# A change to a kernel

A Trainium2 kernel in Tile. Each change is traced through the code before it is run; then its result is given, and at the end why.

## The inputs

From the reference program:

~~~python
D_MODEL = 1024
BATCH = 1
SEQ = 512
DEPTH = 2
GRID_W = 64
CTX_LEN = 256
N_MIXERS = 2
N_A = (DEPTH + 1) // 2
N_B = DEPTH // 2
MLA_HEADS = 8
QK_NOPE = 128
QK_ROPE = 64
V_DIM = 128
QK_DIM = QK_NOPE + QK_ROPE
Q_LORA = 384
KV_LORA = 256
ROPE_THETA = 10000.0
Q_BLOCK = 128
GM_CHUNK = 128
GM_GROUPS = 8
GM_HALF = 2 * D_MODEL
GM_GROUP_DIM = GM_HALF // GM_GROUPS
FFN_HIDDEN = 4 * D_MODEL
N_MOD = 6
EPS = 1e-6
kernel_name = "hybrid_mla_gmlp_prefix_dit"
_drawn_inputs = setup_inputs
def setup_inputs(seed: int = 0) -> dict:
    key = jax.random.key(seed)
    ks = jax.random.split(key, 32)
    D = D_MODEL
    def nrm(k, shape, scale):
        return jax.random.normal(k, shape, jnp.float32) * scale
    def gain(k, shape):
        return 1.0 + 0.05 * jax.random.normal(k, shape, jnp.float32)
    return {
        "x": nrm(ks[0], (BATCH, SEQ, D), 1.0),
        "c": nrm(ks[1], (BATCH, D), 1.0),
        "ctx": nrm(ks[2], (BATCH, CTX_LEN, D), 1.0),
        "c_ctx": nrm(ks[3], (D,), 1.0),
        "ada_w": nrm(ks[4], (DEPTH, D, N_MOD * D), 0.5 * D ** -0.5),
        "ada_b": nrm(ks[5], (DEPTH, N_MOD * D), 0.01),
        "norm_mix_g": gain(ks[6], (DEPTH, D)),
        "norm_ffn_g": gain(ks[7], (DEPTH, D)),
        "mla_wq_a": nrm(ks[8], (N_A, D, Q_LORA), D ** -0.5),
        "mla_q_a_norm": gain(ks[9], (N_A, Q_LORA)),
        "mla_wq_b": nrm(ks[10], (N_A, Q_LORA, MLA_HEADS * QK_DIM), Q_LORA ** -0.5),
        "mla_wkv_a": nrm(ks[11], (N_A, D, KV_LORA + QK_ROPE), D ** -0.5),
        "mla_kv_a_norm": gain(ks[12], (N_A, KV_LORA)),
        "mla_wkv_b": nrm(ks[13], (N_A, KV_LORA, MLA_HEADS * (QK_NOPE + V_DIM)), KV_LORA ** -0.5),
        "mla_q_norm": gain(ks[14], (N_A, QK_DIM)),
        "mla_k_norm": gain(ks[15], (N_A, QK_DIM)),
        "mla_wo": nrm(ks[16], (N_A, MLA_HEADS * V_DIM, D), (MLA_HEADS * V_DIM) ** -0.5),
        "gm_w_in": nrm(ks[17], (N_B, D, 2 * GM_HALF), D ** -0.5),
        "gm_ln_g": gain(ks[18], (N_B, GM_HALF)),
        "gm_ln_b": nrm(ks[19], (N_B, GM_HALF), 0.02),
        "gm_ws": nrm(ks[20], (N_B, GM_GROUPS, GM_CHUNK, GM_CHUNK), GM_CHUNK ** -0.5),
        "gm_bs": gain(ks[21], (N_B, GM_GROUPS, GM_CHUNK)),
        "gm_w_out": nrm(ks[22], (N_B, GM_HALF, D), GM_HALF ** -0.5),
        "ffn_w1": nrm(ks[23], (DEPTH, D, FFN_HIDDEN), D ** -0.5),
        "ffn_w2": nrm(ks[24], (DEPTH, FFN_HIDDEN, D), FFN_HIDDEN ** -0.5),
    }
def setup_inputs(seed=0):
    import zlib
    import numpy as np
    out = dict(_drawn_inputs(seed))
    spreads = {}
    factors = {'ctx': 5.172,
     'norm_mix_g': 3.273,
     'mla_q_a_norm': 8.0,
     'mla_kv_a_norm': 8.0,
     'mla_q_norm': 8.0,
     'mla_k_norm': 8.0,
     'gm_ln_g': 5.787,
     'gm_ln_b': 25.782,
     'gm_bs': 5.685,
     'norm_ffn_g': 4.388}
    for name, (base, spread) in spreads.items():
        noise = np.random.default_rng([zlib.crc32(name.encode()), seed]).standard_normal(out[name].shape)
        drawn = base * np.exp(spread * noise) if base else spread * noise
        out[name] = __import__('jax').numpy.asarray(drawn.astype(out[name].dtype))
    for name, factor in factors.items():
        out[name] = (out[name] * factor).astype(out[name].dtype)
    return out
~~~

## The kernel

This version passes the check below. Parts that the changes do not touch are left out, as marked.

~~~python
from contextlib import ExitStack, contextmanager
from types import SimpleNamespace
import concourse.bass as bass
import concourse.tile as tile
from concourse import mybir
from concourse.masks import make_identity
from concourse._compat import with_exitstack
F32 = mybir.dt.float32
F32R = mybir.dt.float32r
BF16 = mybir.dt.bfloat16
AF = mybir.ActivationFunctionType
ALU = mybir.AluOpType
AX = mybir.AxisListType
P = 128
D = 1024
KT = D // P
SEQ = 512
CTX = 256
TOK = CTX + SEQ
NT = TOK // P
NL = SEQ // P
HEADS = 8
NOPE = 128
ROPE = 64
QK = NOPE + ROPE
QL = 384
KVL = 256
EPS = 1e-6
NP, WP = 1, 14
SP = 1, 255, 255
QD, KV = 2, 2
GT = 1, 5, 1, 5
XA, UB, NB, WA = 4, 3, (2, 2), 3
OL = 300
TICK, TICKN = 8, 2
OPN = [(1, 1, 1, 1), (0, 1, 1, 2), (0, 0, 4)]
PM, PS, PT, OB, BG, RB, DIRECT = 2, 1, 3, 4, 400, 4, 0
@with_exitstack
def hybrid_dit_kernel(
    ctx: ExitStack, tc: tile.TileContext,
    x, c, cx, c_ctx, ada_w, ada_b, norm_mix_g, norm_ffn_g,
    wq_a, q_a_norm, wq_b, wkv_a, kv_a_norm, wkv_b, q_norm, k_norm, wo,
    gm_w_in, gm_ln_g, gm_ln_b, gm_ws, gm_bs, gm_w_out, ffn_w1, ffn_w2,
    rope_cos, rope_sin, out,
):
    nc = tc.nc
    PE, ACT, DVE, POOL = nc.tensor, nc.scalar, nc.vector, nc.gpsimd
    SBUF, PSUM = bass.MemoryType.SB, bass.MemoryType.PSUM
    def pool(stack, name, bufs=1, space=SBUF, side="left"):
        return stack.enter_context(tc.tile_pool(name=name, bufs=bufs, space=space, side=side, reuse_waits="tile"))
    @contextmanager
    def later(offset):
        with tc.high_priority(offset=-offset):
            yield
    per = pool(ctx, "per")
    raws = pool(ctx, "raws")
    def split(src, hi, lo, scale=None, eng=DVE):
        if scale is None:
            ACT.copy(out=hi, in_=src)
            eng.tensor_tensor(out=lo, in0=src, in1=hi.bitcast(F32), op=ALU.subtract)
        else:
            ACT.activation(out=hi, in_=src, func=AF.Copy, scale=scale)
            DVE.scalar_tensor_tensor(out=lo, in0=src, scalar=scale, in1=hi.bitcast(F32),
                                     op0=ALU.mult, op1=ALU.subtract)
    def mm3(o, wh, wl, mh, ml, start, stop):
        PE.matmul(o, lhsT=wh, rhs=mh, start=start, stop=False)
        PE.matmul(o, lhsT=wh, rhs=ml, start=False, stop=False)
        PE.matmul(o, lhsT=wl, rhs=mh, start=False, stop=stop)
    class Weights:
        def __init__(self, wp, size, n):
            self.wp, self.size, self.n = wp, size, n
        def load(self, w, k0, nk, c0, n, name):
            r = raws.tile([P, D], F32, tag="wr", bufs=RB, name=name + "r")
            r = r[:, :nk * n].rearrange("p (k n) -> p k n", k=nk)
            nc.sync.dma_start(out=r, in_=w[k0 * P:(k0 + nk) * P, c0:c0 + n].rearrange("(k p) n -> p k n", p=P))
            return r
        def __call__(self, w, k0, nk, c0, n, name, eng=DVE, after=()):
            bg_state["calls"] = bg_state.get("calls", 0) + 1
            for _ in range(TICKN if bg_state["calls"] > TICK else 0):
                tick()
            r = self.load(w, k0, nk, c0, n, name)
            hi = self.wp.tile([P, self.size], F32R, tag="wh", bufs=self.n, name=name + "h")
            lo = self.wp.tile([P, self.size], F32R, tag="wl", bufs=self.n, name=name + "l")
            hi = hi[:, :nk * n].rearrange("p (k n) -> p k n", k=nk)
            lo = lo[:, :nk * n].rearrange("p (k n) -> p k n", k=nk)
            with ExitStack() as es:
                for ins in after:
                    es.enter_context(tc.issue_after(ins))
                split(r, hi, lo, eng=eng)
            return hi, lo
    ident = per.tile([P, P], F32, name="ident")
    make_identity(nc, ident)
    ones = per.tile([P, P], F32, name="ones")
    POOL.memset(ones, 1.0)
    mhalf = per.tile([P, 16], F32, name="mhalf")
    POOL.memset(mhalf, -0.5)
    def rsq(o, in_, scale, eps, tmp):
        DVE.tensor_scalar(out=tmp, in0=in_, scalar1=scale, scalar2=eps, op0=ALU.mult, op1=ALU.add)
        POOL.tensor_tensor(out=o, in0=tmp, in1=mhalf[:, :o.shape[-1]], op=ALU.pow)
    xT = per.tile([P, KT, SEQ], F32, name="xT")
    cols = per.tile([P, 87], F32, name="cols")
    adab = per.tile([P, 96], F32, name="adab")
    mod = per.tile([P, 2, 6, KT], F32, name="mod")
    sil = per.tile([P, KT, 2], F32, name="sil")
    c4 = per.tile([P, KT, 4], F32R, name="c4")
    sel = per.tile([4, 2], F32, name="sel")
    am = per.tile([P, KT, 2], F32, name="am")
    bm = per.tile([P, KT, 2], F32, name="bm")
    gqk = per.tile([P, 1], F32, name="gqk")
    rb0 = per.tile([P, SEQ // 2], F32, name="rb0")
    nst = per.tile([P, 2, 2, 2, 2, 2], F32, name="nst")
    G_MIX, G_FFN, G_QA, G_KVA, G_LN, B_LN = 16, 32, 48, 51, 55, 71
    DVE.tensor_tensor(out=sel, in0=ident[:4, 0:2], in1=ident[:4, 2:4], op=ALU.add)
    bg_state = {}
    def ada_steps():
        order = [(0, 2), (0, 3), (0, 4), (0, 5), (1, 0), (1, 1), (1, 2), (1, 3), (1, 4), (1, 5)]
        for l, ch in order:
            acc = bg_state["sb"].tile([P, D], F32, tag="ada_acc", bufs=1, name=f"acc{l}{ch}")
            for k in range(KT):
                r = bg_state["sb"].tile([P, D], F32, tag="ada_r", bufs=2, name=f"adr{l}{ch}{k}")
                nc.gpsimd.dma_start(out=r, in_=ada_w[l][k * P:(k + 1) * P, ch * D:(ch + 1) * D])
                if l == 1:
                    if k == 0:
                        DVE.tensor_scalar(out=acc, in0=r, scalar1=sil[:, 0, 0:1], scalar2=None, op0=ALU.mult)
                    else:
                        DVE.scalar_tensor_tensor(out=acc, in0=r, scalar=sil[:, k, 0:1], in1=acc, op0=ALU.mult, op1=ALU.add)
                else:
                    for hf in (slice(0, D // 2), slice(D // 2, D)):
                        POOL.tensor_tensor(out=(acc if k == 0 else r)[:, hf], in0=r[:, hf],
                                           in1=sil[:, k, 0:1].to_broadcast([P, D // 2]), op=ALU.mult)
                        if k:
                            POOL.tensor_tensor(out=acc[:, hf], in0=acc[:, hf], in1=r[:, hf], op=ALU.add)
                if k < KT - 1:
                    yield
            o = bg_state["pt"](f"adr_o{l}{ch}")
            for b in range(KT):
                PE.matmul(o[:, b:b + 1], lhsT=acc[:, b * P:(b + 1) * P], rhs=ones[:, :1], start=True, stop=True)
            i = (l * 6 + ch) * KT
            DVE.tensor_tensor(out=mod[:, l, ch, :], in0=o[:, :KT], in1=adab[:, i:i + KT], op=ALU.add)
            if ch in (1, 4):
                g = (G_MIX if ch == 1 else G_FFN) + l * KT
                DVE.scalar_tensor_tensor(out=mod[:, l, ch, :], in0=mod[:, l, ch, :], scalar=1.0, in1=cols[:, g:g + KT],
                                         op0=ALU.add, op1=ALU.mult)
            yield
    ada = ada_steps()
    bg_state.update(left=80, keep=48)
    def ada_step(n=1):
        for _ in range(n):
            if bg_state["left"] > bg_state["keep"]:
                bg_state["left"] -= 1
                with later(BG):
                    if "after" in bg_state:
                        with tc.issue_after(bg_state["after"]):
                            next(ada)
                    else:
                        next(ada)
    def tick():
        if bg_state.get("tick"):
            ada_step()
    att = ExitStack()
    ap_ = pool(att, "att")
    ckv_h = ap_.tile([P, 2, TOK], F32R, name="ckv_h")
    ckv_l = ap_.tile([P, 2, TOK], F32R, name="ckv_l")
    cq_h = ap_.tile([P, 3, SEQ], F32R, name="cq_h")
    cq_l = ap_.tile([P, 3, SEQ], F32R, name="cq_l")
    rh = ap_.tile([P, TOK], F32R, name="rh")
    rl = ap_.tile([ROPE, TOK], F32R, name="rl")
    epk = ap_.tile([P, NT], F32, name="epk")
    cosT = ap_.tile([P, NT, ROPE], F32, name="cosT")
    sinT = ap_.tile([P, NT, ROPE], F32, name="sinT")
    gq_b = ap_.tile([P, ROPE], F32, name="gq_b")
    gk_b = ap_.tile([P, ROPE], F32, name="gk_b")
    junk = ap_.tile([P, 384], BF16, name="junk")
    def rope(eng, o, v, n, rep, tmp, t0):
        def tab(T):
            return T[:, t0:t0 + n, :].unsqueeze(2).to_broadcast([P, n, rep, ROPE])
        eng.tensor_tensor(out=o, in0=v, in1=tab(cosT), op=ALU.mult)
        for a in range(4):
            b = a ^ 1
            eng.tensor_tensor(out=tmp[:, :, :, a * 16:a * 16 + 16], in0=v[:, :, :, b * 16:b * 16 + 16],
                              in1=tab(sinT)[:, :, :, a * 16:a * 16 + 16], op=ALU.mult)
        eng.tensor_tensor(out=o, in0=o, in1=tmp, op=ALU.add)
    at = SimpleNamespace()
    Ks, Vs, Qs, Os = {}, {}, {}, {}
    HALF_T = SEQ // 2
    rkd = pool(ctx, "rkd", space=bass.MemoryType.DRAM).tile([HEADS, TOK], F32, name="rkd")
    def kv_proj(h):
        wh, wl = at.W(wkv_b, 0, 2, h * 256, 256, f"wkb{h}")
        vh = at.hp.tile([P, NT, P], F32R, tag="vh", bufs=3, name=f"vh{h}")
        vl = at.hp.tile([P, NT, P], F32R, tag="vl", bufs=3, name=f"vl{h}")
        kh = at.hp.tile([P, TOK], F32R, tag="kh", bufs=2, name=f"kh{h}")
        kl = at.hp.tile([P, TOK], F32R, tag="kl", bufs=2, name=f"kl{h}")
        rk = at.hp.tile([P, TOK], F32, tag="rk", bufs=2, name=f"rk{h}")
        Ks[h], Vs[h] = (kh, kl, rk), (vh, vl)
        st = at.hp.tile([P, 3, NT], F32, tag="st", bufs=2, name=f"st{h}")
        T = None
        for u in range(3):
# ... lines 198 to 203 left out
            kn = at.hp.tile([P, 2, NOPE], F32, tag="kn", bufs=2, name=f"kn{h}{u}")
# ... lines 205 to 208 left out
            if u != 1:
                T = at.pt(f"kt{h}{u}")
# ... lines 211 to 217 left out
        DVE.scalar_tensor_tensor(out=st[:, 1, :], in0=st[:, 0, :], scalar=1.0 / QK, in1=epk, op0=ALU.mult, op1=ALU.add)
        POOL.tensor_tensor(out=st[:, 2, :], in0=st[:, 1, :], in1=mhalf[:, :NT], op=ALU.pow)
# ... lines 220 to 222 left out
    def q_proj(p):
        ws = [at.W(wq_b, k, 1, p * 384, 384, f"wqb{p}{k}") for k in range(3)]
        qh = at.hq.tile([P, 2, SEQ], F32R, tag="qh", bufs=2, name=f"qh{p}")
        ql = at.hq.tile([P, 2, SEQ], F32R, tag="ql", bufs=2, name=f"ql{p}")
        sq = [at.hq.tile([P, SEQ], F32R, tag="sq", bufs=4, name=f"sq{p}{h}") for h in range(2)]
        rq = at.hq.tile([P, NL, 2, 3], F32, tag="rq", bufs=2, name=f"rq{p}")
        Qs[p] = (qh, ql, sq, rq)
        for u in range(2):
            T = at.pt(f"qt{p}{u}").rearrange("p (h n) -> p h n", h=2)
            qg = at.hq.tile([P, 2, 2, ROPE], F32, tag="qg", bufs=1, name=f"qg{p}{u}")
            qp = at.hq.tile([P, 2, 2, ROPE], F32, tag="qp", bufs=1, name=f"qp{p}{u}")
            qtm = at.hq.tile([P, 2, 2, ROPE], F32, tag="qtm", bufs=1, name=f"qtm{p}{u}")
            for j in range(2):
# ... lines 236 to 242 left out
                qn = at.hq.tile([P, 2, NOPE], F32, tag="qn", bufs=2, name=f"qn{p}{t}")
# ... lines 244 to 253 left out
            qs = at.hq.tile([P, 2, 2, 2, ROPE], F32R, tag="qs", bufs=1, name=f"qs{p}{u}")
            split(qp, qs[:, :, :, 0, :], qs[:, :, :, 1, :])
            T = at.pt(f"qrt{p}{u}")
# ... lines 257 to 262 left out
            us = slice(2 * u, 2 * u + 2)
            DVE.tensor_scalar(out=rq[:, us, :, 1], in0=rq[:, us, :, 0], scalar1=QK * EPS, scalar2=None, op0=ALU.add)
            POOL.tensor_tensor(out=rq[:, us, :, 2], in0=rq[:, us, :, 1],
                               in1=mhalf[:, :4].rearrange("p (t h) -> p t h", h=2), op=ALU.pow)
            yield
    def drain(g, n=100):
        for _ in range(n):
            if next(g, "end") == "end":
                break
    nka = KVL + ROPE
    with ExitStack() as ini_stack:
        ini = pool(ini_stack, "ini")
        ps = pool(ini_stack, "ps0", space=PSUM)
        bst_ = ExitStack()
        inb = pool(bst_, "inb", side="right")
        W = Weights(inb, 1024, 4)
        def pt(name):
            return ps.tile([P, 512], F32, tag="t", bufs=2, name=name)
        def pa(name):
            return ps.tile([P, 512], F32, tag="a", bufs=6, name=name)
        crow = inb.tile([16, P], F32, name="crow")
        nc.sync.dma_start(out=crow[0:8, :], in_=c.rearrange("l (k p) -> (l k) p", p=P))
        nc.sync.dma_start(out=crow[8:16, :], in_=c_ctx.rearrange("(k p) -> k p", p=P))
        rows = inb.tile([71, P], F32, name="rows")
        r0 = 0
        for v in (norm_mix_g, norm_ffn_g, q_a_norm, kv_a_norm,
                  q_norm[:, :NOPE], k_norm[:, :NOPE], gm_ln_g, gm_ln_b):
            vv = v.rearrange("l (k p) -> (l k) p", p=P) if v.shape[1] > P else v
            n = vv.shape[0]
            nc.scalar.dma_start(out=rows[r0:r0 + n, :], in_=vv)
            r0 += n
        arows = inb.tile([96, P], F32, name="arows")
        nc.scalar.dma_start(out=arows, in_=ada_b.rearrange("l (k p) -> (l k) p", p=P))
        t0 = pt("t_c")
        PE.transpose(t0[:, :16], crow, ident[:16, :16])
        ACT.activation(out=sil.rearrange("p k j -> p j k"), in_=t0[:, :16].rearrange("p (j k) -> p j k", j=2), func=AF.Silu)
        split(sil, c4[:, :, 0:2], c4[:, :, 2:4])
        t1 = pt("t_cols")
        PE.transpose(t1[:, 16:87], rows, ident[:71, :71])
        DVE.tensor_copy(out=cols[:, 16:87], in_=t1[:, 16:87])
        t2 = pt("t_adab")
        PE.transpose(t2[:, :96], arows, ident[:96, :96])
        DVE.tensor_copy(out=adab, in_=t2[:, :96])
        DVE.tensor_tensor(out=gqk, in0=cols[:, 53:54], in1=cols[:, 54:55], op=ALU.mult)
        hh = [ini.tile([P, SEQ], F32R, name=f"hh{k}") for k in range(KT)]
        hl = [ini.tile([P, SEQ], F32R, name=f"hl{k}") for k in range(KT)]
        rsb = inb.tile([P, TOK], F32, name="rsb")
        xcT = inb.tile([P, KT, CTX], F32, name="xcT")
        def ada_quarter(q):
# ... lines 312 to 320 left out
            else:
                row = inb.tile([4, 2, 256], F32, name="adrow", bufs=2)
# ... lines 323 to 338 left out
            def bc(x):
                return x.unsqueeze(2).to_broadcast([P, 2, 2])
# ... lines 341 to 344 left out
        with ExitStack() as xstack:
            xp = pool(xstack, "xp")
            xn = [xp.tile([P, D], F32, name=f"xn{t}") for t in range(NT)]
# ... lines 348 to 352 left out
            ss6 = inb.tile([P, NT], F32, name="ss6")
            rs6 = inb.tile([P, NT], F32, name="rs6")
            rst = inb.tile([P, NT], F32, name="rst")
            for t in range(NT):
                xj = inb.tile([P, D], BF16, tag="xa", bufs=2, name=f"xj{t}")
# ... lines 358 to 373 left out
        rp = [pa("rp0"), pa("rp1")]
# ... lines 375 to 377 left out
        DVE.tensor_copy(out=rsb[:, :CTX], in_=rp[0][:, :CTX])
        DVE.tensor_copy(out=rsb[:, CTX:], in_=rp[1])
        def make_h(k):
            xa = inb.tile([P, TOK], F32, tag="xa", bufs=2, name=f"xa{k}")
            ch = inb.tile([P, CTX], F32R, name="ch", bufs=2)
            cl = inb.tile([P, CTX], F32R, name="cl", bufs=2)
            for j, src, sl, o_h, o_l in ((1, xcT[:, k, :], slice(0, CTX), ch, cl),
                                         (0, xT[:, k, :], slice(CTX, TOK), hh[k], hl[k])):
                A, B = am[:, k, j:j + 1], bm[:, k, j:j + 1]
                DVE.scalar_tensor_tensor(out=xa[:, sl], in0=src, scalar=A, in1=rsb[:, sl], op0=ALU.mult, op1=ALU.mult)
                ACT.activation(out=o_h, in_=xa[:, sl], func=AF.Identity, bias=B)
                DVE.scalar_tensor_tensor(out=o_l, in0=xa[:, sl], scalar=B, in1=o_h.bitcast(F32),
                                         op0=ALU.add, op1=ALU.subtract)
            return ch, cl
        kva = None
        for k in range(KT):
# ... lines 394 to 400 left out
            for t in range(NT):
                a_h, a_l = (ch, cl) if t < 2 else (hh[k], hl[k])
                s = bass.ts(t if t < 2 else t - 2, P)
                mm3(kva[t][:, :nka], a_h[:, s], a_l[:, s], wkh[:, k % 2, :], wkl[:, k % 2, :], k == 0, k == KT - 1)
        wqp = pool(ini_stack, "wqp")
        wqa_h = wqp.tile([P, KT, QL], F32R, name="wqa_h")
        wqa_l = wqp.tile([P, KT, QL], F32R, name="wqa_l")
        for k in range(0, KT, 2):
            r = W.load(wq_a, k, 2, 0, QL, f"wqa{k}")
            split(r, wqa_h[:, k:k + 2, :], wqa_l[:, k:k + 2, :], eng=POOL if SP[2] >> k & 1 else DVE)
        nc.sync.dma_start(out=cosT, in_=rope_cos.rearrange("(t p) r -> p t r", p=P))
        nc.sync.dma_start(out=sinT, in_=rope_sin.rearrange("(t p) r -> p t r", p=P))
        nc.sync.dma_start(out=gq_b, in_=q_norm[:, NOPE:].to_broadcast([P, ROPE]))
        nc.sync.dma_start(out=gk_b, in_=k_norm[:, NOPE:].to_broadcast([P, ROPE]))
        bst_.close()
        hst = ExitStack()
        hp = pool(hst, "hp", side="right")
        W = Weights(hp, 512, WA)
        at.hp, at.W, at.pt, at.pm = hp, W, pt, pa
        kg = hp.tile([P, NT, ROPE], F32, tag="th", bufs=2, name="kg")
        kpe = hp.tile([P, NT, 2, ROPE], F32, tag="rk", bufs=2, name="kpe")
        for t in range(NT):
            st = ini.tile([P, 4], F32, name="kst", bufs=4)
            ACT.activation(out=junk[:, :KVL], in_=kva[t][:, :KVL], func=AF.Square, accum_out=st[:, 0:1])
            ACT.activation(out=junk[:, :ROPE], in_=kva[t][:, KVL:nka], func=AF.Square, accum_out=st[:, 1:2])
            rsq(st[:, 2:3], st[:, 0:1], 1.0 / KVL, EPS, st[:, 3:4])
            DVE.tensor_scalar(out=epk[:, t:t + 1], in0=st[:, 1:2], scalar1=1.0 / QK, scalar2=EPS, op0=ALU.mult, op1=ALU.add)
            ck = wqp.tile([P, QL], F32, tag="ck", name="ck", bufs=3)[:, :KVL]
            DVE.tensor_scalar(out=ck, in0=kva[t][:, :KVL], scalar1=st[:, 2:3], scalar2=None, op0=ALU.mult)
            DVE.tensor_tensor(out=kg[:, t, :], in0=kva[t][:, KVL:nka], in1=gk_b, op=ALU.mult)
            o = pt(f"ckt{t}")
            for j in range(2):
                PE.transpose(o[:, j * P:(j + 1) * P], ck[:, j * P:(j + 1) * P], ident)
            for j in range(2):
                s = slice(t * P, (t + 1) * P)
                split(o[:, j * P:(j + 1) * P], ckv_h[:, j, s], ckv_l[:, j, s], cols[:, G_KVA + j:G_KVA + j + 1])
        cqs = {}
        def latent_q(t):
            o = pa(f"cqt{t}")
            for j in range(3):
                PE.transpose(o[:, j * P:(j + 1) * P], cqs[t][:, j * P:(j + 1) * P], ident)
            for j in range(3):
                s = slice(t * P, (t + 1) * P)
                split(o[:, j * P:(j + 1) * P], cq_h[:, j, s], cq_l[:, j, s], cols[:, G_QA + j:G_QA + j + 1])
        kv0 = kv_proj(0)
        for t in range(NL):
# ... lines 447 to 452 left out
            st = ini.tile([P, 4], F32, name="qst", bufs=4)
            ACT.activation(out=junk[:, :QL], in_=o[:, :QL], func=AF.Square, accum_out=st[:, 0:1])
            rsq(st[:, 2:3], st[:, 0:1], 1.0 / QL, EPS, st[:, 3:4])
            cqs[t] = wqp.tile([P, QL], F32, tag="ck", name="cq", bufs=3)
            DVE.tensor_scalar(out=cqs[t], in0=o[:, :QL], scalar1=st[:, 2:3], scalar2=None, op0=ALU.mult)
        for t in range(NL - QD, NL):
            if t >= KV:
                drain(kv0, 1)
            latent_q(t)
        ktmp = hp.tile([P, NT, ROPE], F32, tag="th", bufs=2, name="ktmp")
        rope(DVE, kpe[:, :, 0:1, :], kg.unsqueeze(2), NT, 1, ktmp.unsqueeze(2), 0)
        DVE.tensor_copy(out=kpe[:, :, 1, :], in_=kpe[:, :, 0, :])
        for u in range(2):
            o = pt(f"krt{u}")
            for j in range(3):
                PE.transpose(o[:, j * P:(j + 1) * P], kpe[:, 3 * u + j, :, :].rearrange("p a r -> p (a r)"), ident)
            s = slice(u * 384, (u + 1) * 384)
            ACT.copy(out=rh[:, s], in_=o[:, :384])
            DVE.tensor_tensor(out=rl[:, s], in0=o[:ROPE, :384], in1=rh[:ROPE, s].bitcast(F32), op=ALU.subtract)
        drain(kv0);
    class Norm:
        def __init__(self, l, ch, sb, name, eng=None):
            self.eng, self.hi, self.lo = eng, {}, {}
            self.l, self.ch, self.sb, self.name = l, ch, sb, name
            self.acc, self.st, self.rb, self.h = [None, None], [None, None], [None, None], []
        def work(self, i, name):
            return per.tile([P, HALF_T], F32, tag=("nacc", "nsq")[i], bufs=NB[i], name=name)
        def add(self, k, half):
            name = self.name
            src = xT[:, k, half * HALF_T:(half + 1) * HALF_T]
            if self.acc[half] is None:
                self.acc[half] = self.work(0, f"{name}acc{half}")
                ACT.activation(out=self.acc[half], in_=src, func=AF.Square)
            else:
                q = self.work(1, f"{name}q{half}{k}")
                ACT.activation(out=q, in_=src, func=AF.Square)
                (self.eng or DVE).tensor_tensor(out=self.acc[half], in0=self.acc[half], in1=q, op=ALU.add)
        def stats(self, half, pt):
            sp = pt(f"{self.name}ss{half}")
            for t in range(2):
                PE.matmul(sp[:, t:t + 1], lhsT=self.acc[half][:, t * P:(t + 1) * P], rhs=ones[:, :1], start=True, stop=True)
            self.st[half] = nst[:, self.l, self.ch // 3, half]
            rsq(self.st[half][:, 1, :], sp[:, :2], 1.0 / D, EPS, self.st[half][:, 0, :])
        def spread(self, half, pt):
            self.rb[half] = pt(f"{self.name}rb{half}")[:, :HALF_T]
            for t in range(2):
                PE.matmul(self.rb[half][:, t * P:(t + 1) * P], lhsT=self.st[half][:, 1, t:t + 1].to_broadcast([P, P]),
                          rhs=ident, start=True, stop=True)
        def apply(self, half, pt):
            sb, name, l, ch = self.sb, self.name, self.l, self.ch
            if not self.h:
                self.h = [(sb.tile([P, SEQ], F32R, tag="hh", bufs=KT, name=f"{name}hh{k}"),
                           sb.tile([P, SEQ], F32R, tag="hl", bufs=KT, name=f"{name}hl{k}")) for k in range(KT)]
# ... lines 506 to 508 left out
            for k in range(KT):
                A, B = mod[:, l, ch + 1, k:k + 1], mod[:, l, ch, k:k + 1]
                xa = sb.tile([P, HALF_T], F32, tag="xa", bufs=XA, name=f"{name}xa{half}{k}")
                h_h, h_l = self.h[k]
                DVE.scalar_tensor_tensor(out=xa, in0=xT[:, k, s], scalar=A, in1=self.rb[half], op0=ALU.mult, op1=ALU.mult)
                self.hi[half, k] = ACT.activation(out=h_h[:, s], in_=xa, func=AF.Identity, bias=B).ins
                ins = DVE.scalar_tensor_tensor(out=h_l[:, s], in0=xa, scalar=B, in1=h_h[:, s].bitcast(F32),
                                               op0=ALU.add, op1=ALU.subtract)
                self.lo[half, k] = ins.ins
    def halves():
        return [(i, slice(i * HALF_T, (i + 1) * HALF_T)) for i in range(2)]
    def residual(l, ch, d, o, s):
        DVE.scalar_tensor_tensor(out=xT[:, d, s], in0=o, scalar=mod[:, l, ch, d:d + 1], in1=xT[:, d, s],
                                 op0=ALU.mult, op1=ALU.add)
    with hst as st_:
        hq = pool(st_, "hq")
        ps = pool(st_, "ps1", space=PSUM)
        def pt(name):
            return ps.tile([P, 512], F32, tag="t", bufs=PT, name=name)
        bg_state.update(pt=pt, sb=hp)
        def pm(name):
            return ps.tile([P, 512], F32, tag="m", bufs=PM, name=name)
        at.hq, at.pt, at.pm = hq, pt, pm
        Pr = {}
        def scores(h, half):
# ... lines 534 to 537 left out
            for t in (2 * half, 2 * half + 1):
                s = slice(t * P, (t + 1) * P)
                S = ps.tile([P, 2, 512], F32, tag="s", bufs=PS, name=f"s{h}{t}")
                ops = [(qh[:, i, s], kh), (qh[:, i, s], kl), (ql[:, i, s], kh), (sq[i][:, s], rh), (sq[i][:ROPE, s], rl)]
                for m, (a, b) in enumerate(ops):
                    for n in range(2):
                        PE.matmul(S[:, n, :384], lhsT=a, rhs=b[:, n * 384:(n + 1) * 384], start=m == 0, stop=m == 4)
                sm = hq.tile([P, 4], F32, tag="sm", bufs=4, name=f"sm{h}{t}")
                rq = rq_[:, t, i, 2:3]
                e = hq.tile([P, 2, 384], F32, tag="p", bufs=4, name=f"p{h}{t}")
                DVE.tensor_tensor_reduce(out=e, in0=S[:, :, :384], in1=rk, op0=ALU.mult, op1=ALU.max, scale=rq,
                                         scalar=-3.0e38, accum_out=sm[:, 0:1])
                DVE.tensor_scalar(out=sm[:, 1:2], in0=sm[:, 0:1], scalar1=-1.0, scalar2=None, op0=ALU.mult)
# ... lines 551 to 554 left out
        def values(h, half):
            vh, vl = Vs[h]
            if half == 0:
                Os[h] = (hq.tile([P, SEQ], F32R, tag="oh", bufs=OB, name=f"oh{h}"),
                         hq.tile([P, SEQ], F32R, tag="ol", bufs=OB, name=f"ol{h}"))
            O = ps.tile([P, 512], F32, tag="o", bufs=1, name=f"o{h}{half}")[:, :HALF_T]
            for jp in range(3):
                T = pt(f"pt{h}{half}{jp}").rearrange("p (j q) -> p j q", j=2)
                for j in range(2):
                    for q in range(2):
                        PE.transpose(T[:, j, q * P:(q + 1) * P], Pr[h, 2 * half + q][:, (2 * jp + j) * P:(2 * jp + j + 1) * P], ident)
                th = hp.tile([P, 2, HALF_T], F32R, tag="th", bufs=2, name=f"th{h}{half}{jp}")
                tl = hp.tile([P, 2, HALF_T], F32R, tag="tl", bufs=2, name=f"tl{h}{half}{jp}")
                split(T, th, tl)
                for j in range(2):
                    jj = 2 * jp + j
                    mm3(O, vh[:, jj, :], vl[:, jj, :], th[:, j, :], tl[:, j, :], jj == 0, jj == NT - 1)
            s = slice(half * HALF_T, (half + 1) * HALF_T)
            split(O, Os[h][0][:, s], Os[h][1][:, s])
        def out_proj(p):
            for dq in range(4):
                with later(OL):
                    wh, wl = W(wo, 2 * p, 2, dq * 256, 256, f"wo{p}{dq}")
                    for d in range(2):
                        o = pm(f"wo{p}{dq}{d}")
                        for h in range(2):
                            s = slice(d * P, (d + 1) * P)
                            mm3(o, wh[:, h, s], wl[:, h, s], *Os[2 * p + h], h == 0, h == 1)
                        residual(0, 2, 2 * dq + d, o, slice(0, SEQ))
                yield
        n0 = Norm(0, 3, hq, "n0", POOL if NP & 1 else DVE)
        def out_last(p, half):
            s_ = slice(half * HALF_T, (half + 1) * HALF_T)
            for dq in range(4):
                wh, wl = W(wo, 2 * p, 2, dq * 256, 256, f"wo{p}{dq}{half}")
                for d in range(2):
                    o = pm(f"wo{p}{dq}{d}{half}")[:, :HALF_T]
                    for h in range(2):
                        s = slice(d * P, (d + 1) * P)
                        mm3(o, wh[:, h, s], wl[:, h, s], Os[2 * p + h][0][:, s_], Os[2 * p + h][1][:, s_], h == 0, h == 1)
                    residual(0, 2, 2 * dq + d, o, s_)
                    n0.add(2 * dq + d, half)
# ... lines 597 to 607 left out
        for i, (h, half) in enumerate(steps):
            if i + 1 < len(steps):
                scores(*steps[i + 1])
            values(h, half)
            ada_step(2)
            for g, n in fill.get((h, half), []):
                drain(g, n)
            if i == len(steps) - 2:
                out_last(3, 0)
        n0.stats(0, pt)
        n0.spread(0, pt)
        ACT.copy(out=rb0, in_=n0.rb[0])
        n0.rb[0] = rb0
        out_last(3, 1)
        ada_step(32 - (80 - bg_state["left"]))
    att.close()
    def up(W, pu, w, c0, hs, name, evac, split_tokens=False, gate=None):
        nb = 4 if split_tokens else 2
        ws = [[W(w, 4 * i, 4, c0 + j * 256, 256, f"{name}w{j}{i}", POOL if split_tokens and WP >> (2 * j + i) & 1 else DVE,
                 [] if gate is None or GT[2 * j + i] < 0 else [x[0, GT[2 * j + i]] for x in (gate.hi, gate.lo)])
               for i in range(2)] for j in range(nb // 2)]
        for i, s in (halves() if split_tokens else [(None, slice(0, SEQ))]):
            for b in range(nb):
                o = pu(f"{name}u{b}{i}")[:, :s.stop - s.start]
                for k in range(KT):
                    wh, wl = ws[b // 2][k // 4]
                    c = slice(b % 2 * P, (b % 2 + 1) * P)
                    mm3(o, wh[:, k % 4, c], wl[:, k % 4, c], hs[k][0][:, s], hs[k][1][:, s], k == 0, k == KT - 1)
                evac(b, o, s)
    def down(W, pd, w, k0, hid, l, ch, name, norm=None, done=None, pt=None):
        nk = len(hid)
        def piece(d2):
            return [W(w, k0 + 4 * i, min(4, nk - 4 * i), d2 * 256, 256, f"{name}w{d2}{i}") for i in range((nk + 3) // 4)]
        def block(ws, d, s, i):
            o = pd(f"{name}o{d}{i}")[:, :s.stop - s.start]
            for k in range(nk):
                wh, wl = ws[k // 4]
                c = slice(d % 2 * P, (d % 2 + 1) * P)
                mm3(o, wh[:, k % 4, c], wl[:, k % 4, c], hid[k][0][:, s], hid[k][1][:, s], k == 0, k == nk - 1)
            residual(l, ch, d, o, s)
        if norm is None and done is None:
            for d2 in range(KT // 2):
                ws = piece(d2)
                for b in range(2):
                    block(ws, 2 * d2 + b, slice(0, SEQ), 0)
            return
        pieces = [piece(d2) for d2 in range(KT // 2)]
        for i, s in halves():
            for d in range(KT):
                block(pieces[d // 2], d, s, i)
                if norm is not None:
                    norm.add(d, i)
                if done is not None and d % 2:
                    done(d - 1, i)
            if norm is not None:
                norm.stats(i, pt)
                norm.apply(i, pt)
    def ffn(l, hids, hs, norm, done, gate=None):
        for cch in range(4):
            hid = [None] * KT
            def evac_at(j0):
                def evac(b, o, s):
                    i = j0 + b
                    n = s.stop - s.start
                    f = wsp.tile([P, SEQ], F32, tag="act", bufs=2, name=f"f{l}a{cch}{i}{s.start}")[:, :n]
                    if hid[i] is None:
                        hp_, n_ = hids[cch % len(hids)]
                        hid[i] = (hp_.tile([P, SEQ], F32R, tag="uh", bufs=n_, name=f"f{l}uh{cch}{i}"),
                                  hp_.tile([P, SEQ], F32R, tag="ul", bufs=n_, name=f"f{l}ul{cch}{i}"))
                    ACT.activation(out=f, in_=o, func=AF.Relu)
                    DVE.tensor_tensor(out=f, in0=f, in1=f, op=ALU.mult)
                    split(f, hid[i][0][:, s], hid[i][1][:, s])
                return evac
            j = 0
            while j < KT:
                sp = cch == 0 and j == 0
                up(W, pu, ffn_w1[l], cch * D + j * P, hs, f"f{l}u{cch}{j}", evac_at(j), split_tokens=sp, gate=gate if sp else None)
                j += 4 if sp else 2
            if cch < 3:
                down(W, pd, ffn_w2[l], cch * KT, hid, l, 5, f"f{l}d{cch}")
            else:
                down(W, pd, ffn_w2[l], cch * KT, hid[:4], l, 5, f"f{l}d{cch}a")
                down(W, pd, ffn_w2[l], cch * KT + 4, hid[4:], l, 5, f"f{l}d{cch}b", norm() if norm else None, done, pt)
# ... lines 691 to 694 left out
    W = Weights(wsp, D, 5)
    def pu(name):
        return psf.tile([P, 512], F32, tag="u", bufs=3, name=name)
    def pd(name):
        return psf.tile([P, 512], F32, tag="d", bufs=3, name=name)
    def pt(name):
        return psf.tile([P, 512], F32, tag="t", bufs=2, name=name)
    vst = ExitStack()
    vp = pool(vst, "vp", side="right")
    with ExitStack() as st_:
        lp = pool(st_, "lpf0")
        bg_state.update(sb=lp, pt=pt)
        n0.sb = hpool
        n0.apply(0, pt)
        n0.stats(1, pt)
        n0.apply(1, pt)
        bg_state.update(tick=True, keep=0, calls=0, after=n0.lo[1, KT - 1])
        n1 = []
        def norm1():
            n1.append(Norm(1, 0, hpool, "n1"))
            return n1[0]
        ffn(0, [(lp, 10)], n0.h, norm1, None, n0)
    with ExitStack() as st_:
        HALF = 2 * D
        G = 8
        lp = pool(st_, "lpg")
        hs = n1[0].h
        v = vp.tile([P, NL, HALF], F32, name="v")
        bst = lp.tile([P, NL, 4, 6], F32, name="bst")
        mv = lp.tile([P, NL, 4], F32, name="mv")
        for q in range(4):
            ws = [W(gm_w_in, 2 * k2, 2, HALF + q * 512, 512, f"gv{q}{k2}") for k2 in range(4)]
            for ts in ((0, 1), (2, 3)) if q == 0 else ((0, 1, 2, 3),):
                acc = {t: (pu if t < 2 else pd)(f"v{q}{t}") for t in ts}
                for k in range(KT):
                    wh, wl = ws[k // 2]
# ... lines 731 to 737 left out
        wsT_h = lp.tile([P, G, P], F32R, name="wsT_h")
        wsT_l = lp.tile([P, G, P], F32R, name="wsT_l")
        rsw = lp.tile([P, G, P], F32, name="rsw")
        bsb = lp.tile([P, G, P], F32, name="bsb")
        nc.scalar.dma_start(out=bsb.rearrange("p g q -> p (g q)"),
                            in_=gm_bs.rearrange("g p -> (g p)").unsqueeze(0).to_broadcast([P, G * P]))
        for g4 in range(2):
# ... lines 745 to 748 left out
            wsf = wsp.tile([P, 4, P], F32, tag="act", bufs=2, name=f"wsf{g4}")
# ... lines 750 to 756 left out
        def gate_in(j):
            def evac(b, o, s):
                u = lp.tile([P, SEQ], F32, tag="u", bufs=UB, name=f"u{j}{b}")
                ACT.activation(out=u, in_=o, func=AF.Gelu)
                us[2 * j + b] = u
            up(W, pu, gm_w_in, j * 256, hs, f"gu{j}", evac)
        def mix(ct):
            g = ct // 2
            vh = lp.tile([P, NL, P], F32R, tag="vh", bufs=2, name=f"gvh{ct}")
            vl = lp.tile([P, NL, P], F32R, tag="vl", bufs=2, name=f"gvl{ct}")
# ... lines 767 to 770 left out
            b2 = lp.tile([P, P], F32, tag="b2", bufs=2, name=f"b2{ct}")
            DVE.scalar_tensor_tensor(out=b2, in0=rsw[:, g, :], scalar=cols[:, B_LN + ct:B_LN + ct + 1],
                                     in1=bsb[:, g, :], op0=ALU.mult, op1=ALU.add)
            m = wsp.tile([P, SEQ], F32, tag="act", bufs=2, name=f"gm{ct}")
# ... lines 775 to 778 left out
            hids[ct] = (lp.tile([P, SEQ], F32R, tag="uh", bufs=6, name=f"guh{ct}"),
                        lp.tile([P, SEQ], F32R, tag="ul", bufs=6, name=f"gul{ct}"))
# ... lines 781 to 787 left out
        for j in range(8):
            mix(2 * j)
            mix(2 * j + 1)
            if j < 7:
                gate_in(j + 1)
            if j % 2 and j < 7:
                cch = j // 2
                down(W, pd, gm_w_out, cch * 4, [hids[4 * cch + i] for i in range(4)], 1, 2, f"gd{cch}")
        vst.close()
        hst = ExitStack()
        fp = pool(hst, "lpf1", side="right")
        n2 = Norm(1, 3, hpool, "n2")
        down(W, pd, gm_w_out, 12, [hids[12 + i] for i in range(4)], 1, 2, "gd3", n2, pt=pt)
    with hst as st_:
        lp = pool(st_, "lpf2")
        def finish(d, half):
            o = pt(f"out{d}{half}")
            for t in range(2):
                for b in range(2):
                    c = (2 * half + t) * P
                    PE.transpose(o[:, (2 * t + b) * P:(2 * t + b + 1) * P], xT[:, d + b, c:c + P], ident)
            f = lp.tile([P, 2, 2 * P], F32, tag="of", bufs=3, name=f"of{d}{half}")
            ACT.copy(out=f.rearrange("p t n -> p (t n)"), in_=o)
            nc.sync.dma_start(out=out[0, half * HALF_T:(half + 1) * HALF_T, d * P:(d + 2) * P]
                              .rearrange("(t p) n -> p t n", p=P), in_=f)
        ffn(1, [(fp, KT), (lp, KT)], n2.h, None, finish)
    nxt.close()
_INS = ['x', 'c', 'ctx', 'c_ctx', 'ada_w', 'ada_b', 'norm_mix_g', 'norm_ffn_g',
# ... lines 816 to 818 left out
_LEAD = {'mla_wq_a', 'mla_wq_b', 'mla_wkv_a', 'mla_wkv_b', 'mla_wo', 'gm_w_in', 'gm_ws', 'gm_bs', 'gm_w_out'}
_OUTS = [((1, 512, 1024), 'float32')]
def _rope_tables():
    import numpy as np
    rows = SEQ // 64
    row = np.repeat(np.arange(rows, dtype=np.float32), 64)
    col = np.tile(np.arange(64, dtype=np.float32), rows)
    half = ROPE // 2
# ... lines 827 to 833 left out
def kernel(**inputs):
# ... lines 835 to 844 left out
    for name, a in named:
        arrays[f"in_{name}_dram"] = a
        ap = nc.dram_tensor(f"in_{name}_dram", a.shape, _mybir.dt.from_np(a.dtype), kind="ExternalInput").ap()
        args.append(ap[0] if name in _LEAD else ap)
    for i, (shape, dtype) in enumerate(_OUTS):
        dt = _mybir.dt.from_np(_np.dtype(dtype))
        args.append(nc.dram_tensor(f"out_{i}_dram", shape, dt, kind="ExternalOutput").ap())
# ... lines 852 to 856 left out
~~~

## The check

Each version is built for the chip and then run in the instruction-level simulator with its race detector on. The run must end, and the outputs must be finite and agree with the reference within bounds. A version can fail by a data race, a semaphore race, a deadlock, NaN or inf, wrong values, a read of memory that it has not written, or a refusal by the build. The simulator fills memory that was never written with NaN and refuses most reads of bytes that still belong to an earlier tile. Tile gives a tile its slot at its first write; tiles of one tag take their slots in the order in which the code first writes them, while other ready work may be reordered; a deadlock over slots is found when the kernel is built.

## Change 1, to the kernel above

~~~diff
--- before.py
+++ after.py
@@ -27,12 +27,16 @@
 KVL = 256
 EPS = 1e-6
 NP, WP = 1, 14
-SP = 1, 255, 255
+SP = 2, 255, 255
 QD, KV = 2, 2
+BGN = 3
+AR = 2, 3
+WN, RA = 4, 0
+ORD = 1
 GT = 1, 5, 1, 5
-XA, UB, NB, WA = 4, 3, (2, 2), 3
+XA, UB, NB, WA = 4, 3, (1, 2), 3
 OL = 300
-TICK, TICKN = 8, 2
+TICK, TICKN = 8, 1
 OPN = [(1, 1, 1, 1), (0, 1, 1, 2), (0, 0, 4)]
 PM, PS, PT, OB, BG, RB, DIRECT = 2, 1, 3, 4, 400, 4, 0
 @with_exitstack
@@ -41,7 +45,7 @@
     x, c, cx, c_ctx, ada_w, ada_b, norm_mix_g, norm_ffn_g,
     wq_a, q_a_norm, wq_b, wkv_a, kv_a_norm, wkv_b, q_norm, k_norm, wo,
     gm_w_in, gm_ln_g, gm_ln_b, gm_ws, gm_bs, gm_w_out, ffn_w1, ffn_w2,
-    rope_cos, rope_sin, out,
+    rope_cos, rope_sin, out, dbg=None,
 ):
     nc = tc.nc
     PE, ACT, DVE, POOL = nc.tensor, nc.scalar, nc.vector, nc.gpsimd
@@ -52,6 +56,9 @@
     def later(offset):
         with tc.high_priority(offset=-offset):
             yield
+    def dump(name, ap):
+        if dbg is not None and name in dbg:
+            nc.sync.dma_start(out=dbg[name], in_=ap)
     per = pool(ctx, "per")
     raws = pool(ctx, "raws")
     def split(src, hi, lo, scale=None, eng=DVE):
@@ -67,12 +74,20 @@
         PE.matmul(o, lhsT=wh, rhs=ml, start=False, stop=False)
         PE.matmul(o, lhsT=wl, rhs=mh, start=False, stop=stop)
     class Weights:
-        def __init__(self, wp, size, n):
+        def __init__(self, wp, size, n, rp=None, rb=0):
             self.wp, self.size, self.n = wp, size, n
+            self.rp, self.rb, self.count = rp, rb, -1
         def load(self, w, k0, nk, c0, n, name):
-            r = raws.tile([P, D], F32, tag="wr", bufs=RB, name=name + "r")
+            self.count += 1
+            rp, rb = (self.rp, self.rb) if self.count % (self.rb + RB) >= RB else (raws, RB)
+            r = rp.tile([P, D], F32, tag="wr", bufs=rb, name=name + "r")
             r = r[:, :nk * n].rearrange("p (k n) -> p k n", k=nk)
-            nc.sync.dma_start(out=r, in_=w[k0 * P:(k0 + nk) * P, c0:c0 + n].rearrange("(k p) n -> p k n", p=P))
+            with ExitStack() as es:
+                if ORD and bg_state.get("load"):
+                    es.enter_context(tc.issue_after(bg_state["load"]))
+                ins = nc.sync.dma_start(out=r, in_=w[k0 * P:(k0 + nk) * P, c0:c0 + n].rearrange("(k p) n -> p k n", p=P))
+                if bg_state.get("order"):
+                    bg_state["load"] = ins.ins
             return r
         def __call__(self, w, k0, nk, c0, n, name, eng=DVE, after=()):
             bg_state["calls"] = bg_state.get("calls", 0) + 1
@@ -97,6 +112,13 @@
     def rsq(o, in_, scale, eps, tmp):
         DVE.tensor_scalar(out=tmp, in0=in_, scalar1=scale, scalar2=eps, op0=ALU.mult, op1=ALU.add)
         POOL.tensor_tensor(out=o, in0=tmp, in1=mhalf[:, :o.shape[-1]], op=ALU.pow)
+    sel32 = per.tile([P, 4, 32], F32, name="sel32")
+    POOL.tensor_tensor(out=sel32[:, 0], in0=ident[:, 0:32], in1=ident[:, 32:64], op=ALU.add)
+    for q in (2, 3):
+        POOL.tensor_tensor(out=sel32[:, 0], in0=sel32[:, 0], in1=ident[:, 32 * q:32 * q + 32], op=ALU.add)
+    for q in (1, 2, 3):
+        POOL.tensor_copy(out=sel32[:, q], in_=sel32[:, 0])
+    sel32 = sel32.rearrange("p q j -> p (q j)")
     xT = per.tile([P, KT, SEQ], F32, name="xT")
     cols = per.tile([P, 87], F32, name="cols")
     adab = per.tile([P, 96], F32, name="adab")
@@ -114,12 +136,13 @@
     bg_state = {}
     def ada_steps():
         order = [(0, 2), (0, 3), (0, 4), (0, 5), (1, 0), (1, 1), (1, 2), (1, 3), (1, 4), (1, 5)]
-        for l, ch in order:
+        for n, (l, ch) in enumerate(order):
+            fast = n >= BGN
             acc = bg_state["sb"].tile([P, D], F32, tag="ada_acc", bufs=1, name=f"acc{l}{ch}")
             for k in range(KT):
-                r = bg_state["sb"].tile([P, D], F32, tag="ada_r", bufs=2, name=f"adr{l}{ch}{k}")
+                r = bg_state["sb"].tile([P, D], F32, tag="ada_r", bufs=AR[fast], name=f"adr{l}{ch}{k}")
                 nc.gpsimd.dma_start(out=r, in_=ada_w[l][k * P:(k + 1) * P, ch * D:(ch + 1) * D])
-                if l == 1:
+                if fast:
                     if k == 0:
                         DVE.tensor_scalar(out=acc, in0=r, scalar1=sil[:, 0, 0:1], scalar2=None, op0=ALU.mult)
                     else:
@@ -132,18 +155,28 @@
                             POOL.tensor_tensor(out=acc[:, hf], in0=acc[:, hf], in1=r[:, hf], op=ALU.add)
                 if k < KT - 1:
                     yield
+            i = (l * 6 + ch) * KT
             o = bg_state["pt"](f"adr_o{l}{ch}")
-            for b in range(KT):
-                PE.matmul(o[:, b:b + 1], lhsT=acc[:, b * P:(b + 1) * P], rhs=ones[:, :1], start=True, stop=True)
-            i = (l * 6 + ch) * KT
-            DVE.tensor_tensor(out=mod[:, l, ch, :], in0=o[:, :KT], in1=adab[:, i:i + KT], op=ALU.add)
+            if fast:
+                r = bg_state["sb"].tile([P, D], F32, tag="ada_r", bufs=AR[fast], name=f"adr{l}{ch}t")
+                red = per.tile([P, 32], F32, tag="red", bufs=2, name=f"red{l}{ch}")
+                DVE.transpose(out=r, in_=acc)
+                DVE.tensor_reduce(out=red, in_=r.rearrange("p (b j) -> p b j", j=32), axis=AX.X, op=ALU.add)
+                PE.matmul(o[:, :32], lhsT=sel32, rhs=red, start=True, stop=True)
+                for q in range(4):
+                    s = slice(32 * q, 32 * q + 32)
+                    DVE.tensor_tensor(out=mod[s, l, ch, :], in0=o[s, q:32:4], in1=adab[s, i:i + KT], op=ALU.add)
+            else:
+                for b in range(KT):
+                    PE.matmul(o[:, b:b + 1], lhsT=acc[:, b * P:(b + 1) * P], rhs=ones[:, :1], start=True, stop=True)
+                DVE.tensor_tensor(out=mod[:, l, ch, :], in0=o[:, :KT], in1=adab[:, i:i + KT], op=ALU.add)
             if ch in (1, 4):
                 g = (G_MIX if ch == 1 else G_FFN) + l * KT
                 DVE.scalar_tensor_tensor(out=mod[:, l, ch, :], in0=mod[:, l, ch, :], scalar=1.0, in1=cols[:, g:g + KT],
                                          op0=ALU.add, op1=ALU.mult)
             yield
     ada = ada_steps()
-    bg_state.update(left=80, keep=48)
+    bg_state.update(left=80, keep=80 - 8 * BGN)
     def ada_step(n=1):
         for _ in range(n):
             if bg_state["left"] > bg_state["keep"]:
@@ -275,7 +308,8 @@
         ps = pool(ini_stack, "ps0", space=PSUM)
         bst_ = ExitStack()
         inb = pool(bst_, "inb", side="right")
-        W = Weights(inb, 1024, 4)
+        W = Weights(inb, 1024, WN, inb, RA)
+        bg_state["order"] = True
         def pt(name):
             return ps.tile([P, 512], F32, tag="t", bufs=2, name=name)
         def pa(name):
@@ -289,10 +323,10 @@
                   q_norm[:, :NOPE], k_norm[:, :NOPE], gm_ln_g, gm_ln_b):
             vv = v.rearrange("l (k p) -> (l k) p", p=P) if v.shape[1] > P else v
             n = vv.shape[0]
-            nc.scalar.dma_start(out=rows[r0:r0 + n, :], in_=vv)
+            nc.gpsimd.dma_start(out=rows[r0:r0 + n, :], in_=vv)
             r0 += n
         arows = inb.tile([96, P], F32, name="arows")
-        nc.scalar.dma_start(out=arows, in_=ada_b.rearrange("l (k p) -> (l k) p", p=P))
+        nc.gpsimd.dma_start(out=arows, in_=ada_b.rearrange("l (k p) -> (l k) p", p=P))
         t0 = pt("t_c")
         PE.transpose(t0[:, :16], crow, ident[:16, :16])
         ACT.activation(out=sil.rearrange("p k j -> p j k"), in_=t0[:, :16].rearrange("p (j k) -> p j k", j=2), func=AF.Silu)
@@ -416,8 +450,9 @@
         hst = ExitStack()
         hp = pool(hst, "hp", side="right")
         W = Weights(hp, 512, WA)
+        bg_state["order"] = False
         at.hp, at.W, at.pt, at.pm = hp, W, pt, pa
-        kg = hp.tile([P, NT, ROPE], F32, tag="th", bufs=2, name="kg")
+        kg = hp.tile([P, NT, ROPE], F32, tag="vh", bufs=3, name="kg")
         kpe = hp.tile([P, NT, 2, ROPE], F32, tag="rk", bufs=2, name="kpe")
         for t in range(NT):
             st = ini.tile([P, 4], F32, name="kst", bufs=4)
@@ -459,7 +494,7 @@
             if t >= KV:
                 drain(kv0, 1)
             latent_q(t)
-        ktmp = hp.tile([P, NT, ROPE], F32, tag="th", bufs=2, name="ktmp")
+        ktmp = hp.tile([P, NT, ROPE], F32, tag="vl", bufs=3, name="ktmp")
         rope(DVE, kpe[:, :, 0:1, :], kg.unsqueeze(2), NT, 1, ktmp.unsqueeze(2), 0)
         DVE.tensor_copy(out=kpe[:, :, 1, :], in_=kpe[:, :, 0, :])
         for u in range(2):
@@ -470,6 +505,7 @@
             ACT.copy(out=rh[:, s], in_=o[:, :384])
             DVE.tensor_tensor(out=rl[:, s], in0=o[:ROPE, :384], in1=rh[:ROPE, s].bitcast(F32), op=ALU.subtract)
         drain(kv0);
+    dump("ckv", ckv_h.bitcast(F32)); dump("cq", cq_h.bitcast(F32))
     class Norm:
         def __init__(self, l, ch, sb, name, eng=None):
             self.eng, self.hi, self.lo = eng, {}, {}
@@ -522,10 +558,11 @@
                                  op0=ALU.mult, op1=ALU.add)
     with hst as st_:
         hq = pool(st_, "hq")
+        hv = pool(st_, "hv", side="right")
         ps = pool(st_, "ps1", space=PSUM)
         def pt(name):
             return ps.tile([P, 512], F32, tag="t", bufs=PT, name=name)
-        bg_state.update(pt=pt, sb=hp)
+        bg_state.update(pt=pt, sb=hv)
         def pm(name):
             return ps.tile([P, 512], F32, tag="m", bufs=PM, name=name)
         at.hq, at.pt, at.pm = hq, pt, pm
@@ -544,7 +581,7 @@
                         PE.matmul(S[:, n, :384], lhsT=a, rhs=b[:, n * 384:(n + 1) * 384], start=m == 0, stop=m == 4)
                 sm = hq.tile([P, 4], F32, tag="sm", bufs=4, name=f"sm{h}{t}")
                 rq = rq_[:, t, i, 2:3]
-                e = hq.tile([P, 2, 384], F32, tag="p", bufs=4, name=f"p{h}{t}")
+                e = hq.tile([P, 2, 384], F32, tag="p", bufs=5, name=f"p{h}{t}")
                 DVE.tensor_tensor_reduce(out=e, in0=S[:, :, :384], in1=rk, op0=ALU.mult, op1=ALU.max, scale=rq,
                                          scalar=-3.0e38, accum_out=sm[:, 0:1])
                 DVE.tensor_scalar(out=sm[:, 1:2], in0=sm[:, 0:1], scalar1=-1.0, scalar2=None, op0=ALU.mult)
@@ -563,8 +600,8 @@
                 for j in range(2):
                     for q in range(2):
                         PE.transpose(T[:, j, q * P:(q + 1) * P], Pr[h, 2 * half + q][:, (2 * jp + j) * P:(2 * jp + j + 1) * P], ident)
-                th = hp.tile([P, 2, HALF_T], F32R, tag="th", bufs=2, name=f"th{h}{half}{jp}")
-                tl = hp.tile([P, 2, HALF_T], F32R, tag="tl", bufs=2, name=f"tl{h}{half}{jp}")
+                th = hv.tile([P, 2, HALF_T], F32R, tag="th", bufs=2, name=f"th{h}{half}{jp}")
+                tl = hv.tile([P, 2, HALF_T], F32R, tag="tl", bufs=2, name=f"tl{h}{half}{jp}")
                 split(T, th, tl)
                 for j in range(2):
                     jj = 2 * jp + j
@@ -619,7 +656,8 @@
         ACT.copy(out=rb0, in_=n0.rb[0])
         n0.rb[0] = rb0
         out_last(3, 1)
-        ada_step(32 - (80 - bg_state["left"]))
+        ada_step(8 * BGN - (80 - bg_state["left"]))
+    dump("x1", xT)
     att.close()
     def up(W, pu, w, c0, hs, name, evac, split_tokens=False, gate=None):
         nb = 4 if split_tokens else 2
@@ -714,6 +752,7 @@
             n1.append(Norm(1, 0, hpool, "n1"))
             return n1[0]
         ffn(0, [(lp, 10)], n0.h, norm1, None, n0)
+    dump("x2", xT)
     with ExitStack() as st_:
         HALF = 2 * D
         G = 8
@@ -798,6 +837,7 @@
         fp = pool(hst, "lpf1", side="right")
         n2 = Norm(1, 3, hpool, "n2")
         down(W, pd, gm_w_out, 12, [hids[12 + i] for i in range(4)], 1, 2, "gd3", n2, pt=pt)
+    dump("x3", xT)
     with hst as st_:
         lp = pool(st_, "lpf2")
         def finish(d, half):
~~~

### Trace

1. Hunks in order.
- Constants: `SP` first entry 2; new `BGN = 3`, `AR`, `WN, RA`, `ORD`; `NB` to `(1, 2)`, so `nacc` has one slot; `TICKN` 2 to 1, `TICK` still 8.
- `dbg`/`dump`: optional DMA, default None.
- `Weights`: optional second raw pool, `count`, load ordering through `issue_after`.
- `sel32`: new [P,128] constant from POOL.
- `ada_steps`: `fast = n >= BGN`, `ada_r` with 2 or 3 slots, and a transpose/reduce/matmul finish.
- `keep=80 - 8 * BGN`; the final attention call becomes `ada_step(8 * BGN - ...)`.
- Rows and `arows` loads move to the gpsimd queue.
- `kg` moves to tag `vh`, `ktmp` to tag `vl`.
- New pool `hv` (right) for `th`, `tl`, `ada_*`; `p` gets 5 slots.

2. Raw pool choice: is `rp` ever None when used? With `RA = 0` and `RB = 4`, `count % 4 >= 4` is false for every count (0, 1, 2, 3, 0...). So `raws, RB` is always picked, also for the later `Weights(hp, 512, WA)` with `rb=0`. Closed by that modulus.

3. Load ordering: could it form a cycle? Each load gets a NoSync edge from the previous load on the same sync queue, in code order. Tag `wr` slots are already first written in code order, so the edge points the way that the slots already go. After `bg_state["order"] = False` all later loads depend only on the last ini load. No backward edge appears.

4. `sel32`: POOL reads and writes SBUF only. `sel32[:, 0]` sums the four 32-column slices of the identity, so sel32[p, j] = 1 when p % 32 = j, then it is copied to q = 1..3. All 128 columns are written before use.

5. The fast finish, index check. The DVE transpose works in 32×32 blocks (the Trainium skill's VectorE page says so), so r[32a+i, 32b+j] = acc[32a+j, 32b+i]. The reduce over j gives red[32a+i, b], and the matmul gives o[32q+j, b] = the total for column 32b+j. Mod column kt·128 + 32q + j needs b = 4kt + q, which is `o[s, q:32:4]`, 8 values for 8 KT. Starts 0, 32, 64, 96 with matching partitions. The arithmetic is right, and only one operand per instruction comes from PSUM.

6. `nacc` with one slot: do halves overlap? `out_last(3, 0)` fills acc 0, `n0.stats(0, pt)` reads it, and only then does `out_last(3, 1)` first write acc 1. In `down` half 0 ends with `norm.stats(i, pt)` before half 1's `norm.add`. The slot's last reader precedes the next first write in the code. Closed.

7. `kg` in `vh` (3 slots of 6·128·4 = 3072 bytes, kg 1536): kg, vh0, vh1 take three slots, and kg is last read by `rope` before attention. `ktmp` and vl0 share three `vl` slots, with no wait for a third. No cycle here.

8. `hv` opens on the right after `hp`, inside the same `st_`, so it closes before hp. The chunks in `hv` finish before it closes: steps are capped at 80 − 56 = 24, which is exactly three chunks of 8 steps. A new `acc` is then taken from `bg_state["sb"]`, already `lp`. Closed for pool lifetime. Space totals depend partly on omitted lines; growth is one `p` slot (3 KiB), 768 bytes in `per` less 1 KiB for `nacc`, and one `ada_r` slot (4 KiB) in `lpf0`. The total cannot be formed.

9. Which chunks are done at the end of attention? The order begins (0,2), (0,3), (0,4), (0,5). Before the change `keep=48` and `ada_step(32 - ...)` gave 32 steps, four chunks, so (0,5) was finished. Now `keep` is 56 and the last call tops up to 24 steps: (0,2), (0,3), (0,4). The writes of `mod[:, 0, 5, :]` are left for later. `n0.apply` reads chunks 3 and 4, which are there.

10. Who writes `mod[:, 0, 5, :]`, and when is it first read? The reader is `residual(l, 5, ...)` in `down` of `ffn(0)`: `scalar=mod[:, l, ch, d:d + 1]`. The writer runs at the eighth tick after `bg_state.update(tick=True, keep=0, calls=0, ...)`: seven `yield`s for k = 0..6, then k = 7 and the finish.

11. Run the calls. `for _ in range(TICKN if bg_state["calls"] > TICK else 0)`: calls 1..8 give no tick.
- `up` cch 0, j = 0, `split_tokens`: nb = 4, 2 × 2 = 4 calls (1–4).
- j = 4: nb = 2, 2 calls (5–6); j = 6: 2 calls (7–8).
- `down` cch 0 with norm and done both None: `piece(0)` with nk = 8 makes calls 9 and 10, two ticks. The generator has then handled k = 0 and k = 1 of (0,5).
- `block(ws, 0, ...)` and `block(ws, 1, ...)` then issue `residual(0, 5, 0..1)`.
The eighth tick is call 16, in `piece(3)`. So d = 0..5 read `mod[:, 0, 5, d]` at calls 10, 12 and 14 before the writing instructions exist in the code.

12. Can something else write it first? `ada_quarter` is left out in part, but the generator's order starts at (0,2), and the baseline finished (0,5) through it in attention. Every `ada_step` before `keep=0` stops at left = 56. Tile orders accesses by code order, so the later write merely waits for the early read; it cannot serve it. The bytes of `mod` lie in `per`, allocated once for the whole kernel.

13. Does the tick total otherwise fit? 16 calls per cch, 64 in all, less 8 gives 56 ticks, equal to the 56 steps left. So chunks (1,0) and on all end within `ffn(0)`, and `norm.apply` finds (1,0) and (1,1). Only (0,5) comes too late.

14. Weighing: the early read is certain on every schedule. `residual` multiplies the block by a column of `mod` never written, which the simulator holds as NaN; the read of unwritten memory comes before any NaN in `xT` or the output. Nothing found earlier fails; space remains a minor uncertainty. The forecast is a read of memory that was never written, with NaN as the other way it could be reported.

Verdict before the run: it reads memory that it has not written, or goes out of bounds (chance of passing: 4 in 100).

### Result

The version read memory that it had not written, or went out of bounds.

~~~text
RuntimeError: Attempt to read data for sbuf tensor mod_80 (id: 13) accessed memory that's uninitialized
~~~

## Trying a fix

Step 11 found this fault: the uninitialized `mod_80` is `mod`, read at slot (0,5) by `residual` after call 10, while tick eight falls at call 16. The repair must supply eight ticks before that read; zeroing `TICK` does so and keeps `BGN = 3`.

~~~diff
--- before.py
+++ after.py
@@ -37,5 +37,5 @@
 XA, UB, NB, WA = 4, 3, (1, 2), 3
 OL = 300
-TICK, TICKN = 8, 1
+TICK, TICKN = 0, 1
 OPN = [(1, 1, 1, 1), (0, 1, 1, 2), (0, 0, 4)]
 PM, PS, PT, OB, BG, RB, DIRECT = 2, 1, 3, 4, 400, 4, 0
~~~

Calls 1 to 8 in `up` now give one tick each, so the finish of (0,5) stands in the code before call 9 and before every `residual(0, 5, ...)`. The 64 calls cover the 56 remaining steps, and (1,0) and (1,1) end by call 24. Pool sizes are unchanged, and the build already passed. The remaining risk is the fast finish, whose first values may be wrong, or its low priority in a slot order not met before. Chance of passing: 88 in 100.

The patched version passed the check.

The pass bears out the cause, though the patched version was not run on a chip. It cures the fault: the eighth step of (0,5) now stands in call 8, ahead of its first reader, and the fast finish stays. It gives up the tick-free first eight calls. `BGN = 4` would be another place, at the price of that chunk's fast finish; it was not run. No run tested the change's other hunks alone.

## Why change 1 failed

The rule is the check's ban on reading memory not yet written, and the order comes from the code: Tile places a later write behind an earlier read and cannot make it supply that read. Before the change `keep=48` and `ada_step(32 - ...)` finished (0,5) in attention. On a chip (not run) the same order would scale the block by leftover SBUF bytes, so the harm is real.

The trace in hindsight. Steps 9 to 11 decided it, and they hold. Step 13 holds too: 8 calls in `up` (4 + 2 + 2 for `cch` 0, four times 2 for the others) and 8 in `down` make 16 per `cch`, 64 in all, so 56 ticks for 56 remaining steps, a total that says nothing of the first chunk's deadline. Step 12 leaned partly on the left-out `ada_quarter`; the message supports it. The space doubt of step 8 is settled as far as the build goes: the failing version reached the simulator, and the patched version keeps the same pools. Its pass also bears out the fast finish of step 5 within the check's bounds.

To carry over. When a change cuts the steps that background work runs before a phase, count the ticks from the new starting point and check that each chunk's last step is issued in the code before its first reader, not merely that the total of ticks equals the steps left.
